# A change to a kernel

A Trainium2 kernel in raw Bass. Each change is traced through the code before it is run; then its result is given, and at the end why.

## The inputs

From the reference program:

~~~python
D_MODEL = 1024
BATCH = 1
SEQ = 512
DEPTH = 1
GRID_W = 64
MLA_HEADS = 8
MLA_NOPE = 64
MLA_ROPE = 32
MLA_V = 64
MLA_QK = MLA_NOPE + MLA_ROPE
Q_LORA = 256
KV_LORA = 128
MLA_WIDTH = MLA_HEADS * MLA_V
ROPE_THETA = 10000.0
Q_BLOCK = 128
NA_HEADS = 8
NA_DH = 64
NA_WIDTH = NA_HEADS * NA_DH
NA_KR_MAX = 8
NA_KC = 16
MIX_WIDTH = MLA_WIDTH + NA_WIDTH
OFF_CQ = 0
OFF_CKV = OFF_CQ + Q_LORA
OFF_KPE = OFF_CKV + KV_LORA
OFF_NA = OFF_KPE + MLA_ROPE
IN_COLS = OFF_NA + 3 * NA_WIDTH
N_GROUPS = 4
EXPERTS_PER_GROUP = 4
N_EXPERTS = N_GROUPS * EXPERTS_PER_GROUP
TOP_K_IN_GROUP = 2
D_EXPERT = 256
EPS = 1e-6
kernel_name = 'hybrid_mla_natten_hiermoe_encoder'
_drawn_inputs = setup_inputs
def setup_inputs(seed: int = 0) -> dict:
    key = jax.random.key(seed)
    ks = jax.random.split(key, 24)
    L, D = DEPTH, D_MODEL
    f32 = jnp.float32
    def nrm(k, shape, scale):
        return jax.random.normal(k, shape, f32) * scale
    def gain(k, shape):
        return 1.0 + 0.05 * jax.random.normal(k, shape, f32)
    return {
        'x': jax.random.normal(ks[0], (BATCH, SEQ, D), f32),
        'g_mix_norm': gain(ks[1], (L, D)),
        'w_in': nrm(ks[2], (L, D, IN_COLS), D ** -0.5),
        'g_q_a': gain(ks[3], (L, Q_LORA)),
        'w_q_b': nrm(ks[4], (L, Q_LORA, MLA_HEADS * MLA_QK), Q_LORA ** -0.5),
        'g_kv_a': gain(ks[5], (L, KV_LORA)),
        'w_kv_b': nrm(ks[6], (L, KV_LORA, MLA_HEADS * (MLA_NOPE + MLA_V)), KV_LORA ** -0.5),
        'g_mla_q': gain(ks[7], (L, MLA_QK)),
        'g_mla_k': gain(ks[8], (L, MLA_QK)),
        'g_na_q': gain(ks[9], (L, NA_DH)),
        'g_na_k': gain(ks[10], (L, NA_DH)),
        'na_rpb': nrm(ks[11], (L, NA_HEADS, 2 * NA_KR_MAX - 1, 2 * NA_KC - 1), 0.1),
        'g_mla_out': gain(ks[12], (L, MLA_WIDTH)),
        'g_na_out': gain(ks[13], (L, NA_WIDTH)),
        'w_out': nrm(ks[14], (L, MIX_WIDTH, D), MIX_WIDTH ** -0.5),
        'g_ffn_norm': gain(ks[15], (L, D)),
        'w_router_group': nrm(ks[16], (L, D, N_GROUPS), D ** -0.5),
        'b_router_group': nrm(ks[17], (L, N_GROUPS), 0.01),
        'w_router_expert': nrm(ks[18], (L, D, N_EXPERTS), D ** -0.5),
        'b_router_expert': nrm(ks[19], (L, N_EXPERTS), 0.01),
        'w_gate': nrm(ks[20], (L, N_EXPERTS, D, D_EXPERT), D ** -0.5),
        'w_up': nrm(ks[21], (L, N_EXPERTS, D, D_EXPERT), D ** -0.5),
        'w_down': nrm(ks[22], (L, N_EXPERTS, D_EXPERT, D), D_EXPERT ** -0.5),
    }
def setup_inputs(seed=0):
    import zlib
    import numpy as np
    out = dict(_drawn_inputs(seed))
    spreads = {}
    factors = {'b_router_group': 16.044, 'b_router_expert': 8.0}
    for name, (base, spread) in spreads.items():
        noise = np.random.default_rng([zlib.crc32(name.encode()), seed]).standard_normal(out[name].shape)
        drawn = base * np.exp(spread * noise) if base else spread * noise
        out[name] = __import__('jax').numpy.asarray(drawn.astype(out[name].dtype))
    for name, factor in factors.items():
        out[name] = (out[name] * factor).astype(out[name].dtype)
    return out
~~~

## The kernel

This version passes the check below. Parts that the changes do not touch are left out, as marked.

~~~python
import math
import numpy as np
import concourse.bass as bass
from concourse import mybir
from contextlib import ExitStack
P = 128
SEQ, D_MODEL = 512, 1024
T = SEQ // P
KD = D_MODEL // P
GRID_W = 64
ROWS = SEQ // GRID_W
TCOLS = GRID_W // T
ROPE_BASE = 10000.0
H = 8
NOPE, ROPE, DV = 64, 32, 64
QK = NOPE + ROPE
# ... lines 17 to 19 left out
NAW = H * DH
# ... lines 21 to 27 left out
WIN = [(max(P * t - HALF, 0), min(P * t + P + HALF, SEQ)) for t in range(T)]
G, EPG = 4, 4
E = G * EPG
# ... lines 31 to 37 left out
NROW = R_BIAS + G + E
TOP = 2
CAP, BLK = 96, 32
ITEMS = E * CAP // P
EXTRA = TOP * SEQ // (CAP + 1)
FAR = 1 << 20
RING = 5
# ... lines 45 to 52 stand in the diff
    ALU = mybir.AluOpType
    ACT = mybir.ActivationFunctionType
    i32, u32 = mybir.dt.int32, mybir.dt.uint32
    AX = mybir.AxisListType
    ctx = ExitStack()
    with ctx:
        def sem(name):
            return ctx.enter_context(nc.semaphore(name))
# ... lines 61 to 63 left out
        def at(kb, *shape, parts=P):
            n = math.prod(shape)
            a = arena[0:parts, int(kb * KB):int(kb * KB) + n]
            if len(shape) == 2:
                return a.rearrange("p (a b) -> p a b", a=shape[0])
            if len(shape) == 3:
                return a.rearrange("p (a b c) -> p a b c", a=shape[0], b=shape[1])
            return a
        rope_cos, rope_sin = at(146.5, T, ROPE), at(203.5, T, ROPE)
        x_sb = at(0, T, D_MODEL)
# ... lines 74 to 85 left out
        wkvb_sb = at(99, H * (NOPE + DV))
        lat = at(103, T, LAT)
# ... lines 88 to 94 stand in the diff
        v_sb = at(171, T, H * DV)
        rb = at(187, H, 256)
# ... lines 97 to 101 left out
        PT = [at(199, 4, P), at(201, 4, P)]
        s_bias = [at(90.5, 256), at(91.5, 256)]
        o_lat = at(110, T, NAW)
        o_na = at(155, 2, NAW)
# ... lines 106 to 119 stand in the diff
        hidT = [at(144, 2, P), at(145, 2, P)]
        y_sb = [at(110, D_MODEL), at(114, D_MODEL), at(136, D_MODEL)]
        route = at(118, T, P)
# ... lines 123 to 130 stand in the diff
        def sm(*shape):
            n = math.prod(shape)
            a = small[:, pos[0]:pos[0] + n]
            pos[0] += n
            if len(shape) == 2:
                a = a.rearrange("p (a b) -> p a b", a=shape[0])
            if len(shape) == 3:
                a = a.rearrange("p (a b c) -> p a b c", a=shape[0], b=shape[1])
            return a
        cols = sm(NCOL)
        rows = sm(NROW)
# ... lines 142 to 146 left out
        rs_na = sm(2, T, H)
        ms_qk = sm(T, 3, H)
        rs_qk = sm(T, 3, H)
        mhalf = sm(32)
        kpr = sm(T, ROPE)
# ... lines 152 to 159 stand in the diff
        most_i = sm(1).bitcast(i32)
        x_number = sm(EXTRA)
        x_expert = sm(EXTRA).bitcast(i32)
        counts = sm(E)
        nmax = sm(2, H)
# ... lines 165 to 167 left out
        rs_x1 = sm(T)
        ms_o = sm(2, T)
        rs_o = sm(2, T)
        bank = [ctx.enter_context(nc.psum_tensor(f"bank{i}", [P, 512], fp32)) for i in range(8)]
        TPB = [bank[0], bank[1]]
        MMB = bank[2:6]
        SB = [bank[2], bank[3]]
        RB = [bank[4], bank[4], bank[4], bank[2]]
        OB = [bank[4], bank[5]]
        GU = [bank[2], bank[3]]
        YR = [[bank[4], bank[5]], [bank[6], bank[7]]]
        YB = [bank[6], bank[7]]
# ... lines 180 to 201 left out
        s_x1sq, s_h2s, s_lg, s_lgr = sem("x1_squared"), sem("h2_ready"), sem("logits_ready"), sem("logits_read")
        s_var, s_root = sem("variance_ready"), sem("root_ready")
        s_k, s_zeros, s_zero = sem("constants_in"), sem("zeros_ready"), sem("slots_zeroed")
        s_pick, s_exps, s_sel = sem("tops_ready"), sem("top_exps_ready"), sem("choice_ready")
        s_rank, s_cnt, s_slot = sem("ranks_ready"), sem("ranks_read"), sem("slots_ready")
        s_counted, s_countr = sem("experts_counted"), sem("expert_counts_read")
        s_most, s_extra, s_final = sem("most_ready"), sem("extra_experts_ready"), sem("final_slots_ready")
        s_disp, s_over = sem("rows_dispatched"), sem("overflow_dispatched")
        s_wgu = [sem(f"w_gate_up_in{r}") for r in range(RING)]
        s_wdn = [sem(f"w_down_in{r}") for r in range(RING)]
        s_xg = [sem(f"item_rows_in{r}") for r in range(3)]
        s_tt, s_te = sem("expert_transposed"), sem("expert_transposes_read")
# ... lines 214 to 221 stand in the diff
        NA_TURN[30] = ("mixa", 0, 0)
        SIDE_TURNS = {1: [("mixa", 1, 0)], 3: [("mixa", 2, 0)], 5: [("mixb", 0, 0)], 7: [("mixa", 3, 0)],
# ... lines 224 to 237 left out
        def bank_read(p):
            kind, t, h = order[p]
# ... lines 240 to 252 left out
        product = {key: n for n, key in enumerate(products)}
# ... lines 254 to 260 left out
                    13: ("b", 2, 0), 14: ("b", 2, 1)}
        groups = list(GROUP_AT.values()) + [("b", T - 1, 0), ("b", T - 1, 1)]
# ... lines 263 to 270 stand in the diff
            return 2 * g + b if g < 2 else 3 * g - 2 + b if g <= LAST else 3 * g + b
        def turn_h(g):
            return 3 * g + 6 if g < LAST - 1 else 2 * LAST + g + 2 if g <= LAST else 3 * g + 2
        def loads_of(g):
            return [(4 * g + b) // 3 if g < ITEMS else E + g - ITEMS for b in range(4)]
# ... lines 276 to 301 left out
        def _(sp):
            sp.dma_start(x_sb[:, 0, :], x[0]).then_inc(s_x[0], 16)
# ... lines 304 to 306 left out
            for t in range(1, T):
                sp.dma_start(x_sb[:, t, :], x[t]).then_inc(s_x[t], 16)
            sp.dma_start(w_k.rearrange("p k n -> p (k n)"), w_in_k).then_inc(s_win[1], 16)
            sp.dma_start(wqb_sb, w_qb.rearrange("(k p) n -> p k n", p=P)).then_inc(s_wqb, 16)
            sp.dma_start(wkvb_sb, w_kvb).then_inc(s_wkvb, 16)
            sp.dma_start(w_q.rearrange("p k n -> p (k n)"), w_in_q).then_inc(s_win[2], 16)
            sp.dma_start(w_v.rearrange("p k n -> p (k n)"), w_in_v).then_inc(s_win[3], 16)
            base = RPB_PAD + (RPB_R // 2) * RPB_C + (KC // 2 - 1)
            first = RPB_N + 2 * RPB_PAD - base - RB_RUN
            for h in range(H):
                src = bass.AP(tensor=rpb_d.tensor, offset=first - h * RPB_R * RPB_C,
                              ap=[[1, TCOLS], [RPB_C, ROWS], [1, RB_RUN]])
# ... lines 319 to 327 stand in the diff
            def load_gu(n, e):
                sp.dma_start(w_gu[n % RING].rearrange("p (q k) f -> p q (k f)", q=4),
                             row(w_gu_d, e)).then_inc(s_wgu[n % RING], 16)
            def load_dn(n, e):
                sp.dma_start(w_dn[n % RING], row(w_dn_d, e)).then_inc(s_wdn[n % RING], 16)
            def row(w, e):
                return (w[e:e + 1] if isinstance(e, int) else w[bass.ds(e, 1)]).rearrange("o q p f -> p (o q) f")
            def expert(n):
                if n < E:
                    return n
                sp.wait_ge(s_extra, 1)
                return sp.value_load(x_expert[0:1, n - E:n - E + 1], min_val=0, max_val=E - 1)
            sp.wait_ge(s_tp, turn["q", T - 1, 1] + 1)
            load_wo(0)
            sp.dma_start(w_r_sb, w_r).then_inc(s_wr, 16)
            sp.dma_start(konst, consts_d).then_inc(s_k, 16)
            load_dn(0, 0)
            sp.wait_ge(s_mm, NAV + T)
            load_wo(1)
            load_gu(0, 0)
            sp.wait_ge(s_S, MU)
            load_gu(1, 1)
            for half in range(2):
                sp.wait_ge(s_pv[half], MU // 2)
            load_dn(1, 1)
            sp.wait_ge(s_y, group["a", T - 1, 1] + 1)
            load_gu(3, 3)
            sp.wait_ge(s_S, 2 * MU)
            load_dn(3, 3)
            load_dn(4, 4)
            sp.wait_ge(s_mx, 2 * MU)
            load_gu(2, 2)
            for half in range(2):
                sp.wait_ge(s_pv[half], MU)
            load_dn(2, 2)
            sp.wait_ge(s_y, len(groups))
            load_gu(4, 4)
            for t in range(T):
                sp.wait_ge(s_x1, group["b", t, 1] + 1)
                sp.dma_start(out[t], x_sb[:, t, :]).then_inc(s_out, 16)
            for g in range(LAST):
                for n in range(RING, E + 1):
                    if last_item(n - RING) == g:
                        sp.wait_ge(s_gu, g + 1)
                        load_gu(n, expert(n))
                for n in range(RING, E + 1):
                    if last_item(n - RING) == g - 1:
                        sp.wait_ge(s_dn, 2 * g)
                        load_dn(n, expert(n))
            def extra_sp(g):
                n = E + g - ITEMS
                sp.wait_ge(s_dn, 2 * g)
                e = expert(n)
# ... lines 381 to 386 stand in the diff
            sp.wait_ge(s_add[LAST % 3], added_before(LAST) + 16)
        @block.gpsimd
        def _(pool):
            n = [0]
            def link(ins):
                n[0] += 1
                ins.then_inc(c_pool, 1)
                pool.wait_ge(c_pool, n[0])
# ... lines 395 to 397 left out
            def inverse_root_of(ms, rs):
                link(nc.gpsimd.tensor_scalar(ms, ms, EPS, None, ALU.add))
                nc.gpsimd.tensor_tensor(rs, ms, mhalf[:, 0:1], ALU.pow).then_inc(s_root, 1)
            link(nc.gpsimd.memset(ident, 1.0))
            nc.gpsimd.affine_select(out=ident, in_=ident, compare_op=ALU.is_equal, fill=0.0, base=0,
# ... lines 403 to 409 stand in the diff
            def square(i, dst, src, evacs):
                pool.wait_ge(s_mme, evacs)
                if i >= 2:
                    pool.wait_ge(s_sqf, i - 1)
                nc.gpsimd.tensor_tensor(dst, src, src, ALU.mult).then_inc(s_sqr, 1)
# ... lines 415 to 433 left out
            for w, (name, buf) in enumerate((("nak", nak), ("naq", naq))):
                for t in range(T):
# ... lines 436 to 442 stand in the diff
                v = bm[kind].rearrange("p h (c r) -> p h c r", r=ROWS)
                for lo, hi in ((0, min(nj, RPB_C - off)), (min(nj, RPB_C - off), nj)):
                    if lo < hi:
                        src = bass.AP(tensor=rb.tensor, offset=rb.offset + RB_RUN - 1 - off - lo,
                                      ap=[list(rb.ap[0]), [256, H], [-1, hi - lo], [-RPB_C, ROWS]])
# ... lines 448 to 458 left out
                pool.wait_ge(s_osq, half * T + t + 1)
                inverse_root_of(ms_o[:, half, t:t + 1], rs_o[:, half, t:t + 1])
# ... lines 461 to 484 stand in the diff
            x1_root(0)
            out_root(1, 1)
# ... lines 487 to 490 left out
            out_root(1, 3)
            dispatch(1)
# ... lines 493 to 524 stand in the diff
                add(g + 2, 0)
                added(g + 1, 1)
                added(g + 2, 0)
                add(g + 2, 1)
            added(LAST - 1, 1)
# ... lines 530 to 536 left out
        def _(act):
            act.dma_start(cols, cols_d).then_inc(s_cols, 16)
            act.dma_start(rows, rows_d.to_broadcast([P, NROW])).then_inc(s_rows, 16)
# ... lines 540 to 542 left out
            def link(ins):
                n[0] += 1
                ins.then_inc(c_act, 1)
                act.wait_ge(c_act, n[0])
# ... lines 547 to 550 left out
            def projection(name, t, dst, width):
# ... lines 552 to 554 left out
                nc.scalar.activation(dst[:, t, :], product_bank(i)[:, 0:width], ACT.Copy,
                                     scale=rs_x[:, t:t + 1]).then_inc(s_mme, 1)
# ... lines 557 to 569 left out
            def qk_turned(t):
                for w, (dst, col) in enumerate(((kT, C_KG), (qT, C_QG))):
                    for b in range(2):
                        p = turn[("k", "q")[w], t, b]
                        act.wait_ge(s_tp, p + 1)
                        nc.scalar.activation(dst[:, 4 * b:4 * b + 4, t * P:(t + 1) * P],
                                             TPB[p % 2][0:QK, :].rearrange("p (a b) -> p a b", a=4), ACT.Copy,
                                             scale=cols[0:QK, col:col + 1]).then_inc(s_tpa[p % 2], 1)
            def na_turned(name, t):
# ... lines 579 to 581 left out
                nc.scalar.activation(dst[:, :, t * P:(t + 1) * P],
                                     TPB[p % 2][:, :].rearrange("p (a b) -> p a b", a=4), ACT.Copy,
                                     scale=cols[:, col:col + 1]).then_inc(s_tpa[p % 2], 1)
            def out_squares(half, t):
                act.wait_ge(s_oe, half * T + t + 1)
                nc.scalar.activation(junk[:, 0:NAW] if half else scrap, o_na[:, t % 2, :] if half else o_lat[:, t, :], ACT.Square,
                                     scale=NAW ** -0.5, accum_out=ms_o[:, half, t:t + 1]).then_inc(s_osq, 1)
            def x1_squares(t):
                act.wait_ge(s_x1, group["b", t, 1] + 1)
                link(nc.scalar.activation(junk, x_sb[:, t, :], ACT.Square, scale=D_MODEL ** -0.5,
                                          accum_out=ms_x1[:, t:t + 1]))
# ... lines 593 to 599 stand in the diff
                nc.scalar.activation(r[:, 68:72], r[:, 0:G], ACT.Exp, bias=r[:, 73:74],
                                     accum_out=r[:, 72:73])
# ... lines 602 to 635 left out
            for n_ in range(MU):
                t, h = divmod(n_, H)
                u = MU + n_
                lo, hi = WIN[t]
# ... lines 640 to 660 left out
            h2_rows(2)
            top_exps(2)
# ... lines 663 to 689 stand in the diff
                                     scale=tag_sb[:, g, 1:2]).then_inc(s_ya, 1)
# ... lines 691 to 700 stand in the diff
            left_y(LAST)
            def extra_act(g):
# ... lines 703 to 706 left out
        def _(dve):
            n = [0]
            def link(ins):
                n[0] += 1
                ins.then_inc(c_dve, 1)
                dve.wait_ge(c_dve, n[0])
            dve.wait_ge(s_cols, 16)
            link(nc.vector.tensor_scalar(cols[:, C_QG:C_QG + 1], cols[:, C_QG:C_QG + 1], QK ** -0.5, None, ALU.mult))
            nc.vector.tensor_scalar(cols[:, C_NQ:C_NQ + 1], cols[:, C_NQ:C_NQ + 1], DH ** -0.5, None,
                                    ALU.mult).then_inc(s_gc, 1)
            def with_gain(dst, key, blocks, col):
                p = turn[key]
                dve.wait_ge(s_tp, p + 1)
                nc.vector.tensor_tensor(dst, TPB[p % 2][:, 0:blocks * P].rearrange("p (a b) -> p a b", a=blocks),
                                        cols[:, col:col + blocks].unsqueeze(2).to_broadcast([P, blocks, P]),
                                        ALU.mult).then_inc(s_tpe[p % 2], 1)
# ... lines 723 to 726 left out
            for t in range(T):
                dve.wait_ge(s_sqr, t + 1)
                for j, (a, b) in enumerate(((0, Q_LORA), (Q_LORA, Q_LORA + KV_LORA), (Q_LORA + KV_LORA, LAT))):
                    last = nc.vector.tensor_reduce(ms_lat[:, t, j:j + 1], sq[t % 2][:, a:b], AX.X, ALU.add)
                last.then_inc(s_sqf, 1)
# ... lines 732 to 734 left out
            nc.vector.tensor_scalar(rs_lat, rs_lat, EPS, None, ALU.add).then_inc(s_var, 1)
            dve.wait_ge(s_root, root["lat", 0] + 1)
            for t in range(T):
                nc.vector.tensor_scalar(lat[:, t, 0:Q_LORA], lat[:, t, 0:Q_LORA], rs_lat[:, t, 0:1], None, ALU.mult)
                nc.vector.tensor_scalar(lat[:, t, Q_LORA:Q_LORA + KV_LORA], lat[:, t, Q_LORA:Q_LORA + KV_LORA],
                                        rs_lat[:, t, 1:2], None, ALU.mult).then_inc(s_latn, 1)
# ... lines 741 to 804 left out
            def side_turn(key):
                kind, t, b = key
# ... lines 807 to 812 left out
            def add_projected(key):
                kind, t, b = key
# ... lines 815 to 818 left out
                nc.vector.scalar_tensor_tensor(xh, YB[b][:, :], rs_o[:, half, t:t + 1], xh,
                                               ALU.mult, ALU.add).then_inc(s_x1, 1)
            def logits_out(t):
# ... lines 822 to 829 left out
                nc.vector.scalar_tensor_tensor(logits[:, t, :], RB[t][:, G:G + E], rs_x1[:, t:t + 1],
                                               rows[:, R_BIAS + G:R_BIAS + G + E], ALU.mult, ALU.add).then_inc(s_lgr, 1)
# ... lines 832 to 843 left out
                nc.vector.tensor_scalar(r[:, 75:76], em[:, 0:1], -1.0, None, ALU.mult).then_inc(s_pick, 1)
# ... lines 845 to 849 left out
                nc.vector.tensor_tensor(sels[:, t, 0:E], r[:, 80:96], r[:, 96:112], ALU.add).then_inc(s_sel, 1)
            def chosen(t, k):
                return route[:, t, 80 + E * k:80 + E * (k + 1)]
            def ranks_out(t):
                early, slot, over = (sels[:, t, E * i:E * (i + 1)] for i in (1, 2, 3))
                dve.wait_ge(s_rank, t + 1)
                nc.vector.tensor_tensor(slot, RB[t][:, 32:32 + E], konst[:, K_BASE:K_BASE + E], ALU.add)
                nc.vector.tensor_scalar(over, RB[t][:, 32:32 + E], CAP - 0.5, float(FAR), ALU.is_gt, ALU.mult).then_inc(s_cnt, 1)
                dve.wait_ge(s_cnt, t + 1)
                link(nc.vector.tensor_tensor(early, slot, over, ALU.add))
                for k in range(TOP):
# ... lines 861 to 874 stand in the diff
            for u in range(MU + 1):
                if u < MU:
# ... lines 877 to 881 left out
                if u > 0:
# ... lines 883 to 892 left out
                    if u in (13, 14, 15, 16):
                        na_norm(1, u - 13)
# ... lines 895 to 902 stand in the diff
                lo, hi = WIN[t]
                kind = 0 if t == 0 else 2 if t == T - 1 else 1
                dve.wait_ge(s_S, MU + n + 1)
                dve.wait_ge(s_ex, MU + n - 1)
                nc.vector.tensor_tensor_reduce(out=s_bias[n % 2][:, 0:hi - lo], in0=SB[n % 2][:, 0:hi - lo],
# ... lines 908 to 913 left out
            for s in range(MU // 2):
# ... lines 915 to 923 left out
                for key in SIDE_TURNS.get(s, []):
                    side_turn(key)
# ... lines 926 to 933 stand in the diff
            add_projected(("b", T - 1, 0))
# ... lines 935 to 945 stand in the diff
                dve.wait_ge(s_countr, 1)
                link(nc.vector.tensor_scalar(x_tmp, counts, float(CAP), None, ALU.is_gt))
                for bound in range(CAP + P, SEQ, P):
                    link(nc.vector.scalar_tensor_tensor(x_tmp, counts, float(bound), x_tmp, ALU.is_gt, ALU.add))
# ... lines 950 to 962 left out
                nc.vector.tensor_copy(x_expert, x_number).then_inc(s_extra, 1)
            def slots_out():
# ... lines 965 to 968 left out
                link(nc.vector.tensor_tensor(over, over, x_adj.unsqueeze(1).to_broadcast([P, T, E]), ALU.mult))
                link(nc.vector.tensor_tensor(slot, slot, over, ALU.add))
                for k in range(TOP):
                    link(nc.vector.tensor_tensor(x_prod[:, :, k, :], route[:, :, 80 + E * k:80 + E * (k + 1)], slot, ALU.mult))
# ... lines 973 to 979 stand in the diff
                    dve.wait_ge(s_tt, n + 1)
                    if b == 0 and g >= 2:
                        dve.wait_ge(s_gu, g - 1)
                    nc.vector.tensor_tensor(xT[g % 2][:, 4 * b:4 * b + 4, :],
                                            (YR[1] if g == 1 else TPB)[b][:, :].rearrange("p (a b) -> p a b", a=4),
                                            cols[:, C_FFN + 4 * b:C_FFN + 4 * b + 4].unsqueeze(2)
                                            .to_broadcast([P, 4, P]), ALU.mult).then_inc(s_te, 1)
            def hidden(g):
                dve.wait_ge(s_sil, g + 1)
                if g >= 2:
                    dve.wait_ge(s_tt, turn_h(g - 2) + 1)
                nc.vector.tensor_tensor(hid[g % 2], sil[g % 2], GU[g % 2][:, F:2 * F], ALU.mult).then_inc(s_hid, 1)
            def hidden_read(g):
                n = turn_h(g)
                dve.wait_ge(s_tt, n + 1)
# ... lines 995 to 998 left out
            def right_y(g):
                dve.wait_ge(s_dn, 2 * g + 2)
                if g >= 3:
# ... lines 1002 to 1018 stand in the diff
                if g > 0:
# ... lines 1020 to 1034 stand in the diff
            passes(dve, extra_dve)
        @block.tensor
        def _(pe):
            def transposes(key, blocks):
# ... lines 1039 to 1041 left out
                for b, s in enumerate(blocks):
                    last = nc.tensor.transpose(TPB[p % 2][0:s.shape[-1], b * P:(b + 1) * P], s, ident)
                last.then_inc(s_tp, 1)
# ... lines 1045 to 1059 left out
            def projection_chunk(name, t, k, w, width):
                i = product[name, t]
                last = nc.tensor.matmul(product_bank(i)[:, 0:width], hT[:, k, t * P:(t + 1) * P], w[:, k, :],
                                        start=(k == 0), stop=(k == KD - 1))
                if k == KD - 1:
                    last.then_inc(s_mm, 1)
# ... lines 1066 to 1087 left out
            for t in range(T):
                pe.wait_ge(*bank_read(turn["lat", t, 0]))
                i = product["q0", t]
                for lo, hi, w in ((0, 512, "q"), (512, H * QK, "q"), (0, 512, "kv"), (512, H * (NOPE + DV), "kv")):
                    bank_free(i)
                    for k in ((0, 1) if w == "q" else (2,)):
                        rhs = wqb_sb[:, k, lo:hi] if w == "q" else wkvb_sb[:, lo:hi]
                        last = nc.tensor.matmul(product_bank(i)[:, 0:hi - lo], latT[:, k, t * P:(t + 1) * P], rhs,
# ... lines 1096 to 1170 left out
            def out_projection(key, part):
# ... lines 1172 to 1183 left out
                for k in (2 * part, 2 * part + 1):
                    last = nc.tensor.matmul(YB[b][:, :], src[:, k, :], w_o[half][:, k, b * 512:(b + 1) * 512],
# ... lines 1186 to 1188 left out
            def router(t):
# ... lines 1190 to 1196 left out
                for k in range(KD):
                    last = nc.tensor.matmul(RB[t][:, 0:G + E], h2T[t % 2][:, k, :], w_r_sb[:, k, :],
                                            start=(k == 0), stop=(k == KD - 1))
                last.then_inc(s_lg, 1)
            def ranks(t):
                pe.wait_ge(s_k, 16)
                pe.wait_ge(s_sel, t + 1)
                for i in range(t + 1):
                    last = nc.tensor.matmul(RB[t][:, 32:32 + E], konst[:, K_ONE:K_ONE + P] if i < t else konst[:, K_TRI:K_TRI + P],
# ... lines 1206 to 1260 left out
            for t in range(T):
                last = nc.tensor.matmul(bank[3][:, 0:E], konst[:, K_ONE:K_ONE + P], sels[:, t, 0:E],
                                        start=(t == 0), stop=(t == T - 1))
            last.then_inc(s_counted, 1)
            for p in (len(order) - 2, len(order) - 1):
                pe.wait_ge(*bank_read(p))
            def x_turns(g):
                into = YR[1] if g == 1 else TPB
                pe.wait_ge(s_xg[g % 3], 16 * (g // 3 + 1))
                for b in range(2):
                    if g >= 2:
# ... lines 1272 to 1278 stand in the diff
                if g == 0:
                    pe.wait_ge(s_cnt, T)
# ... lines 1281 to 1286 left out
                for k in range(KD):
                    for b, n in enumerate(loads_of(g)):
                        last = nc.tensor.matmul(GU[g % 2][BLK * b:BLK * (b + 1), :], xT[g % 2][:, k, BLK * b:BLK * (b + 1)],
                                                w_gu[n % RING][:, k, :], start=(k == 0), stop=(k == KD - 1))
                last.then_inc(s_gu, 1)
            def hid_turns(g):
                pe.wait_ge(s_hid, g + 1)
                for k in range(2):
                    last = nc.tensor.transpose(GU[g % 2][:, k * P:(k + 1) * P], hid[g % 2][:, k * P:(k + 1) * P], ident)
                last.then_inc(s_tt, 1)
            def down(g):
                pe.wait_ge(s_te, turn_h(g) + 1)
                if g >= 2:
                    pe.wait_ge(s_ya, g - 1)
# ... lines 1301 to 1303 left out
                for half in range(2):
                    for k in range(2):
                        for b, n in enumerate(loads_of(g)):
                            last = nc.tensor.matmul(YR[g % 2][half][BLK * b:BLK * (b + 1), :],
# ... lines 1308 to 1310 left out
                    last.then_inc(s_dn, 1)
# ... lines 1312 to 1327 left out
def kernel(**inputs):
# ... lines 1329 to 1342 left out
    rows = np.concatenate([
# ... lines 1344 to 1353 left out
    cos = np.stack([np.cos(ang), np.cos(ang)], axis=2).reshape(SEQ, ROPE)
    sin = np.stack([-np.sin(ang), np.sin(ang)], axis=2).reshape(SEQ, ROPE)
    rope = np.stack([tiled(cos.astype(f32)), tiled(sin.astype(f32))]).transpose(0, 2, 1, 3)
    p = np.arange(P, dtype=f32)
# ... lines 1358 to 1365 stand in the diff
    arrays = {
        "x": tiled(a["x"][0]), "cols": cols, "rows": rows, "rope": rope,
        "rpb": np.pad(a["na_rpb"].reshape(-1), RPB_PAD)[::-1], "consts": konst, "w_in_lat": by_part(0, LAT),
# ... lines 1369 to 1384 left out
~~~

## The check

Each version is built for the chip and then run in the instruction-level simulator with its race detector on. The run must end, and the outputs must be finite and agree with the reference within bounds. A version can fail by a data race, a semaphore race, a deadlock, NaN or inf, wrong values, a read of memory that it has not written, or a refusal by the build. The simulator fills memory that was never written with NaN and refuses most reads of bytes that still belong to an earlier tile. The race detector takes semaphore waits and drains, with what follows from them, as order. Queue order serves between TensorE's matmuls and transposes, except in the row-tile case below; on another engine it does not order a compute instruction's write after an earlier compute instruction's read, whatever the distance. It also counts as data races, when nothing orders them, two engines on one PSUM bank and 32-partition quadrant, reads included; two matmuls from different row tiles of one tiling mode into one bank and quadrant; and two Pool instructions in which different Q7 cores both read or both write the same 16 partitions, the cores being counted from each operand's start partition. A wait on an engine's compute instruction covers its earlier compute instructions. Most reads of SBUF or PSUM bytes last written under another tensor's name are refused, padding included.

## Change 1, to the kernel above

~~~diff
--- before.py
+++ after.py
@@ -45,8 +45,9 @@
 K_TRI, K_ONE, K_E, K_BASE, K_I = 0, P, 2 * P, 2 * P + E, 2 * P + 2 * E
 K_ROW = K_I + EXTRA
 K_CUT = K_ROW + T
-NK = K_CUT + 2 * ITEMS
+NK = K_CUT + 2 * ITEMS + 1
 TILES = ITEMS + EXTRA
+ROW = D_MODEL + 4
 def build(nc, x, cols_d, rows_d, rope_d, rpb_d, consts_d, w_in_lat, w_in_k, w_in_q, w_in_v, w_qb, w_kvb, w_out, w_r,
           w_gu_d, w_dn_d, out):
     fp32 = mybir.dt.float32
@@ -88,7 +89,7 @@
         latT = at(110, 3, SEQ)
         bm_n = [WIN[0][1] - WIN[0][0], WIN[1][1] - WIN[1][0], WIN[T - 1][1] - WIN[T - 1][0]]
         bm = [at(120, H, bm_n[0]), at(126, H, bm_n[1]), at(134, H, bm_n[2])]
-        zero = at(120, D_MODEL)
+        zero = at(119.9375, ROW)
         naq = at(147, T, NAW)
         nak = at(155, T, NAW)
         nav = at(163, T, NAW)
@@ -106,14 +107,14 @@
         mixTA = [at(140, 4, P), at(142, 4, P)]
         mixTB = at(144, 4, P)
         scrap = at(144, NAW)
-        h2s = [at(93 + 4 * t, D_MODEL) for t in range(T)]
+        h2s = [at(92.875 + 4.015625 * t, ROW) for t in range(T)]
         h2T = [at(147, KD, P), at(114, KD, P)]
         junk = at(151, D_MODEL)
         w_r_sb = at(88, KD, G + E)
         konst = at(89, NK)
         w_gu = [at(kb, KD, 2 * F) for kb in (16, 48, 120, 32, 64)]
         w_dn = [at(kb, 2, D_MODEL) for kb in (80, 171, 195, 179, 187)]
-        xg = [at(155, D_MODEL), at(159, D_MODEL), at(163, D_MODEL)]
+        xg = [at(154.9375 + 4.015625 * i, ROW) for i in range(3)]
         xT = [at(147, KD, P), at(167, KD, P)]
         sil = [at(140, F), at(141, F)]
         hid = [at(142, F), at(143, F)]
@@ -123,8 +124,8 @@
         sels = at(109, T, 64)
         x_end, x_start, x_tmp, x_adj = (at(92.5 + i / 16, E) for i in range(4))
         x_hit = at(152, EXTRA, E)
-        tag_sb = at(92.75, TILES, 2)
-        tag_row = at(88.65, 2, TILES).bitcast(i32)
+        tag_sb = at(153, TILES, 2)
+        tag_row = at(153.25, TILES, 2).bitcast(i32)
         x_prod = at(151, T, TOP, E)
         ident = at(203, P)
         pos = [0]
@@ -152,8 +153,6 @@
         rope_tmp = at(136, H * ROPE)
         kpe_tmp = sm(ROPE)
         logits = sm(T, E)
-        tags = sm(T, TOP, 2)
-        tag_fill = sm(2 * TILES)
         slots = [sm(T, TOP).bitcast(i32) for _ in range(2)]
         slot_f = sm(3, T, TOP)
         most = sm(1)
@@ -214,8 +213,7 @@
         s_gu, s_sil, s_hid = sem("gate_up_ready"), sem("silu_ready"), sem("hidden_ready")
         s_dn, s_ya, s_yv = sem("down_ready"), sem("y_left_copied"), sem("y_right_copied")
         s_add = [sem(f"y{r}_added_to_out") for r in range(3)]
-        s_fill, s_wts, s_tagged, s_tag, s_tok = (sem("tag_fill_ready"), sem("weights_ready"), sem("tags_dispatched"),
-                                                 sem("tags_in"), sem("tag_rows_ready"))
+        s_wts, s_tag = sem("row_tags_ready"), sem("tile_tags_ready")
         c_act, c_dve, c_pool = sem("act_chain"), sem("dve_chain"), sem("pool_chain")
         MU = T * H
         NA_TURN = {18 + t: ("nak", t, 0) for t in range(T)} | {23 + t: ("naq", t, 0) for t in range(T)}
@@ -263,8 +261,7 @@
         group = {key: n for n, key in enumerate(groups)}
         ROUTER_AT = {12: 0, 14: 1}
         RANKS_AT = {13: 0, 15: 1}
-        x_dram = nc.dram_tensor("slot_rows", ((ITEMS + EXTRA) * P, D_MODEL), fp32, kind="Internal").ap()
-        tag_dram = nc.dram_tensor("slot_tags", (TILES * P, 2), fp32, kind="Internal").ap()
+        x_dram = nc.dram_tensor("slot_rows", ((ITEMS + EXTRA) * P, ROW), fp32, kind="Internal").ap()
         out_rows = out.rearrange("t p d -> (t p) d")
         LAST = ITEMS
         def turn_x(g, b):
@@ -319,9 +316,7 @@
                 sp.dma_start(rb[:, h, 0:RB_RUN], src).then_inc(s_rb, 16)
             sp.wait_ge(s_zeros, 1)
             sp.dma_start(x_dram.rearrange("(r p) d -> p r d", p=P),
-                         zero.unsqueeze(1).to_broadcast([P, ITEMS + EXTRA, D_MODEL])).then_inc(s_zero, 16)
-            sp.wait_ge(s_fill, 1)
-            sp.dma_start(tag_dram.rearrange("(p r) c -> p (r c)", p=P), tag_fill).then_inc(s_zero, 16)
+                         zero.unsqueeze(1).to_broadcast([P, ITEMS + EXTRA, ROW])).then_inc(s_zero, 16)
             def load_wo(half):
                 sp.dma_start(w_o[half], w_out[4 * half * P:4 * (half + 1) * P].rearrange("(k p) n -> p k n", p=P))\
                     .then_inc(s_wo[half], 16)
@@ -381,6 +376,7 @@
                 load_gu(n, e)
                 load_dn(n, e)
                 sp.wait_ge(s_tt, turn_x(g - 3, 1) + 1)
+                sp.wait_ge(s_tag, g - 2)
                 sp.dma_start(xg[g % 3], x_dram[g * P:(g + 1) * P, :]).then_inc(s_xg[g % 3], 16)
             passes(sp, extra_sp)
             sp.wait_ge(s_out, 16 * T)
@@ -403,7 +399,6 @@
                                     pattern=[[-1, P]], channel_multiplier=1).then_inc(s_id, 1)
             link(nc.gpsimd.memset(mhalf, -0.5))
             nc.gpsimd.memset(zero, 0.0).then_inc(s_zeros, 1)
-            nc.gpsimd.memset(tag_fill, float(FAR)).then_inc(s_fill, 1)
             for t in range(T):
                 pool.wait_ge(s_sqx, t + 1)
                 inverse_root_of(ms_x[:, t:t + 1], rs_x[:, t:t + 1])
@@ -436,7 +431,7 @@
                     square(3 * T + w * T + t, sq_qk[t % 2][:, 0:NAW], buf[:, t, :], mme_after(product[name, t]))
                 inverse_root((name, 0), flat(rs_na[:, w]), T * H)
             pool.wait_ge(s_rb, 16 * H)
-            pool.wait_ge(s_zero, 32)
+            pool.wait_ge(s_zero, 16)
             pool.wait_ge(s_tp, turn["q", T - 1, 1] + 1)
             for kind, off in ((0, HALF // ROWS), (1, 0), (2, 0)):
                 nj = bm_n[kind] // ROWS
@@ -461,24 +456,21 @@
             def x1_root(t):
                 pool.wait_ge(s_x1sq, t + 1)
                 inverse_root_of(ms_x1[:, t:t + 1], rs_x1[:, t:t + 1])
+            def send(t, k, at_slot, rows, done):
+                lo = 2 * k
+                nc.gpsimd.indirect_dma_start(
+                    out=bass.AP(tensor=x_dram.tensor, offset=0, ap=[[2, (ITEMS + EXTRA) * P * (ROW // 2) - D_MODEL // 2],
+                                                                    [1, D_MODEL + 2]]),
+                    out_offset=bass.IndirectOffsetOnAxis(ap=at_slot[:, t, k:k + 1], axis=0),
+                    in_=h2s[t][:, lo:lo + D_MODEL + 2], in_offset=None,
+                    bounds_check=rows * P * (ROW // 2) - D_MODEL // 2 - 1, oob_is_err=False).then_inc(done, 16)
             def dispatch(t):
-                pool.wait_ge(s_zero, 32)
+                pool.wait_ge(s_zero, 16)
                 pool.wait_ge(s_h2s, t + 1)
+                pool.wait_ge(s_wts, t + 1)
                 pool.wait_ge(s_slot, t + 1)
                 for k in range(TOP):
-                    nc.gpsimd.indirect_dma_start(
-                        out=x_dram, out_offset=bass.IndirectOffsetOnAxis(ap=slots[0][:, t, k:k + 1], axis=0),
-                        in_=h2s[t], in_offset=None,
-                        bounds_check=ITEMS * P - 1, oob_is_err=False).then_inc(s_disp, 16)
-            def dispatch_tags(t, of, done, rows):
-                for k in range(TOP):
-                    nc.gpsimd.indirect_dma_start(
-                        out=tag_dram, out_offset=bass.IndirectOffsetOnAxis(ap=of[:, t, k:k + 1], axis=0),
-                        in_=tags[:, t, k, :], in_offset=None,
-                        bounds_check=rows * P - 1, oob_is_err=False).then_inc(done, 16)
-            def early_tags(t):
-                pool.wait_ge(s_wts, t + 1)
-                dispatch_tags(t, slots[0], s_tagged, ITEMS)
+                    send(t, k, slots[0], ITEMS, s_disp)
             for t in range(T):
                 out_root(0, t)
             out_root(1, 0)
@@ -493,32 +485,32 @@
             x1_root(3)
             dispatch(2)
             dispatch(3)
-            for t in range(T):
-                early_tags(t)
-            pool.wait_ge(s_final, 1)
-            for t in range(T):
+            def overflow(t):
+                pool.wait_ge(s_final, 1)
                 for k in range(TOP):
-                    nc.gpsimd.indirect_dma_start(
-                        out=x_dram, out_offset=bass.IndirectOffsetOnAxis(ap=slots[1][:, t, k:k + 1], axis=0),
-                        in_=h2s[t], in_offset=None,
-                        bounds_check=(ITEMS + EXTRA) * P - 1, oob_is_err=False).then_inc(s_over, 16)
-                dispatch_tags(t, slots[1], s_over, TILES)
+                    send(t, k, slots[1], ITEMS + EXTRA, s_over)
             pool.wait_ge(s_out, 16 * T)
             def add(g, run):
                 pool.wait_ge(s_ya, g + 1)
                 pool.wait_ge(s_yv, g + 1)
-                pool.wait_ge(s_tok, 1 if g < ITEMS else 2)
+                pool.wait_ge(s_tag, g + 1)
                 nc.gpsimd.indirect_dma_start(
-                    out=out_rows, out_offset=bass.IndirectOffsetOnAxis(ap=tag_row[:, run, g:g + 1], axis=0),
+                    out=out_rows, out_offset=bass.IndirectOffsetOnAxis(ap=tag_row[:, g, run:run + 1], axis=0),
                     in_=y_sb[g % 3], in_offset=None,
                     bounds_check=SEQ - 1, oob_is_err=False, compute_op=ALU.add).then_inc(s_add[g % 3], 16)
             def added(g, run):
                 pool.wait_ge(s_add[g % 3], added_before(g) + 16 * (run + 1))
             for g in range(0, ITEMS, 3):
                 add(g, 0)
+                if g == 0:
+                    overflow(0)
+                    overflow(1)
                 added(g, 0)
                 add(g, 1)
                 add(g + 1, 0)
+                if g == 0:
+                    overflow(2)
+                    overflow(3)
                 added(g, 1)
                 added(g + 1, 0)
                 add(g + 1, 1)
@@ -593,7 +585,7 @@
                 act.sem_inc(s_x1sq, 1)
             def h2_rows(t):
                 act.wait_ge(s_root, root["x1", t] + 1)
-                nc.scalar.activation(h2s[t], x_sb[:, t, :], ACT.Copy, scale=rs_x1[:, t:t + 1]).then_inc(s_h2s, 1)
+                nc.scalar.activation(h2s[t][:, 2:2 + D_MODEL], x_sb[:, t, :], ACT.Copy, scale=rs_x1[:, t:t + 1]).then_inc(s_h2s, 1)
             def top_exps(t):
                 act.wait_ge(s_pick, t + 1)
                 r = route[:, t, :]
@@ -663,27 +655,24 @@
             x1_squares(T - 1)
             h2_rows(T - 1)
             top_exps(T - 1)
-            nc.scalar.activation(junk[:, 1023:1024], junk[:, 1023:1024], ACT.Silu)
+            nc.scalar.activation(junk[:, 0:1], junk[:, 0:1], ACT.Silu)
             def load_x(g):
+                if g >= 3:
+                    act.wait_ge(s_tt, turn_x(g - 3, 1) + 1)
+                    act.wait_ge(s_tag, g - 2)
                 nc.scalar.dma_start(xg[g % 3], x_dram[g * P:(g + 1) * P, :]).then_inc(s_xg[g % 3], 16)
             act.wait_ge(s_disp, 16 * TOP * T)
             for g in range(3):
                 load_x(g)
-            act.wait_ge(s_tt, turn_x(0, 1) + 1)
             load_x(3)
             def silu(g):
                 act.wait_ge(s_gu, g + 1)
                 if g >= 2:
                     act.wait_ge(s_hid, g - 1)
                 nc.scalar.activation(sil[g % 2], GU[g % 2][:, 0:F], ACT.Silu).then_inc(s_sil, 1)
-            def load_tags(lo, hi):
-                nc.scalar.dma_start(tag_sb[:, lo:hi, :],
-                                    tag_dram[lo * P:hi * P].rearrange("(g p) c -> p g c", p=P)).then_inc(s_tag, 16)
-            act.wait_ge(s_tagged, 16 * TOP * T)
-            load_tags(0, ITEMS)
             def left_y(g):
                 act.wait_ge(s_dn, 2 * g + 1)
-                act.wait_ge(s_tag, 16 if g < ITEMS else 32)
+                act.wait_ge(s_tag, g + 1)
                 if g >= 3:
                     act.wait_ge(s_add[g % 3], added_before(g))
                 nc.scalar.activation(y_sb[g % 3][:, 0:512], YR[g % 2][0][:, :], ACT.Copy,
@@ -691,10 +680,8 @@
             for g in range(LAST + 1):
                 silu(g)
                 if g + 4 <= LAST:
-                    act.wait_ge(s_tt, turn_x(g + 1, 1) + 1)
                     if g + 4 == LAST:
-                        act.wait_ge(s_over, 2 * 16 * TOP * T)
-                        load_tags(ITEMS, TILES)
+                        act.wait_ge(s_over, 16 * TOP * T)
                     load_x(g + 4)
                 if g > 0:
                     left_y(g - 1)
@@ -861,14 +848,17 @@
                     link(nc.vector.tensor_tensor_reduce(out=route[:, t, 112:128], in0=chosen(t, k), in1=early, scale=1.0,
                                                         scalar=0.0, op0=ALU.mult, op1=ALU.add,
                                                         accum_out=slot_f[:, 0, t, k:k + 1]))
-                nc.vector.tensor_copy(slots[0][:, t, :], slot_f[:, 0, t, :]).then_inc(s_slot, 1)
+                nc.vector.scalar_tensor_tensor(slots[0][:, t, :], slot_f[:, 0, t, :], float(ROW // 2),
+                                               konst[:, K_E:K_E + 2], ALU.mult, ALU.add).then_inc(s_slot, 1)
             def weights_out(t):
                 r = route[:, t, :]
                 dve.wait_ge(s_exps, t + 1)
                 link(nc.vector.tensor_scalar(r[:, 76:77], r[:, 74:75], 1.0, None, ALU.add))
                 link(nc.vector.tensor_tensor(r[:, 77:78], r[:, 76:77], r[:, 72:73], ALU.mult))
-                link(nc.vector.reciprocal(tags[:, t, 0, 1:2], r[:, 77:78]))
-                nc.vector.tensor_tensor(tags[:, t, 1, 1:2], tags[:, t, 0, 1:2], r[:, 74:75], ALU.mult).then_inc(s_wts, 1)
+                link(nc.vector.reciprocal(h2s[t][:, 1:2], r[:, 77:78]))
+                link(nc.vector.tensor_tensor(h2s[t][:, ROW - 1:ROW], h2s[t][:, 1:2], r[:, 74:75], ALU.mult))
+                nc.vector.tensor_copy(h2s[t][:, 0:1], konst[:, K_ROW + t:K_ROW + t + 1])
+                nc.vector.tensor_copy(h2s[t][:, ROW - 2:ROW - 1], konst[:, K_ROW + t:K_ROW + t + 1]).then_inc(s_wts, 1)
             for t in range(T):
                 qk_means(t)
                 qk_norm(t)
@@ -895,8 +885,6 @@
                     if u - 1 in NA_TURN and NA_TURN[u - 1][0] == "mixa":
                         side_turn(NA_TURN[u - 1])
             dve.wait_ge(s_k, 16)
-            for k in range(TOP):
-                link(nc.vector.tensor_copy(tags[:, :, k, 0], konst[:, K_ROW:K_ROW + T]))
             dve.wait_ge(s_bm, 1)
             def biased(n):
                 t, h = divmod(n, H)
@@ -926,8 +914,8 @@
                 if s in ROUTER_AT:
                     logits_out(ROUTER_AT[s])
                 if s in RANKS_AT:
+                    weights_out(RANKS_AT[s])
                     ranks_out(RANKS_AT[s])
-                    weights_out(RANKS_AT[s])
             attn_out(1, T - 1)
             side_turn(("mixb", T - 1, 0))
             logits_out(2)
@@ -935,11 +923,11 @@
             add_projected(("b", T - 1, 1))
             side_turn(("h2", T - 1, 0))
             side_turn(("h2", T - 1, 1))
+            weights_out(2)
             ranks_out(2)
-            weights_out(2)
             logits_out(T - 1)
+            weights_out(T - 1)
             ranks_out(T - 1)
-            weights_out(T - 1)
             def extras_out():
                 dve.wait_ge(s_counted, 1)
                 nc.vector.tensor_copy(counts, bank[3][:, 0:E]).then_inc(s_countr, 1)
@@ -973,7 +961,9 @@
                 link(nc.vector.tensor_reduce(slot_f[:, 1], x_prod, AX.X, ALU.add))
                 link(nc.vector.tensor_scalar(slot_f[:, 2], slot_f[:, 1], ITEMS * P - 0.5, float(FAR), ALU.is_lt, ALU.mult))
                 link(nc.vector.tensor_tensor(slot_f[:, 2], slot_f[:, 2], slot_f[:, 1], ALU.add))
-                nc.vector.tensor_copy(slots[1], slot_f[:, 2]).then_inc(s_final, 1)
+                nc.vector.scalar_tensor_tensor(slots[1], slot_f[:, 2], float(ROW // 2),
+                                               konst[:, K_E:K_E + 2].unsqueeze(1).to_broadcast([P, T, TOP]),
+                                               ALU.mult, ALU.add).then_inc(s_final, 1)
             def x_read(g):
                 for b in range(2):
                     n = turn_x(g, b)
@@ -1002,17 +992,19 @@
                     dve.wait_ge(s_add[g % 3], added_before(g))
                 nc.vector.tensor_scalar(y_sb[g % 3][:, 512:1024], YR[g % 2][1][:, :], tag_sb[:, g, 1:2], None,
                                         ALU.mult).then_inc(s_yv, 1)
-            def tag_rows(lo, hi):
-                dve.wait_ge(s_tag, 16 if lo == 0 else 32)
-                if lo == 0:
-                    for run in range(2):
-                        cut = konst[:, K_CUT + run * ITEMS:K_CUT + (run + 1) * ITEMS]
-                        last = nc.vector.tensor_tensor(tag_row[:, run, lo:hi], tag_sb[:, lo:hi, 0], cut, ALU.add)
-                else:
-                    last = nc.vector.tensor_copy(tag_row[:, 0, lo:hi], tag_sb[:, lo:hi, 0])
-                last.then_inc(s_tok, 1)
+            def tile_tags(g):
+                dve.wait_ge(s_xg[g % 3], 16 * (g // 3 + 1))
+                row = xg[g % 3]
+                link(nc.vector.tensor_tensor(tag_sb[:, g, :], row[:, 0:2], row[:, ROW - 2:ROW], ALU.add))
+                cut = konst[:, K_CUT + 2 * min(g, ITEMS - 1):K_CUT + 2 * min(g, ITEMS - 1) + 2]
+                if g >= ITEMS:
+                    cut = konst[:, K_CUT + 2 * ITEMS:K_CUT + 2 * ITEMS + 1].to_broadcast([P, 2])
+                nc.vector.tensor_tensor(tag_row[:, g, :], tag_sb[:, g, 0:1].to_broadcast([P, 2]), cut, ALU.add)\
+                    .then_inc(s_tag, 1)
             x_read(0)
+            tile_tags(0)
             x_read(1)
+            tile_tags(1)
             extras_out()
             for g in range(LAST + 1):
                 hidden(g)
@@ -1020,15 +1012,14 @@
                     right_y(g - 1)
                 if g + 2 <= LAST:
                     x_read(g + 2)
+                    tile_tags(g + 2)
                 hidden_read(g)
                 if g == 0:
                     slots_out()
-                    tag_rows(0, ITEMS)
-                if g == LAST - 1:
-                    tag_rows(ITEMS, TILES)
             right_y(LAST)
             def extra_dve(g):
                 x_read(g)
+                tile_tags(g)
                 hidden(g)
                 hidden_read(g)
                 right_y(g)
@@ -1272,7 +1263,7 @@
                         pe.wait_ge(s_te, turn_x(g - 1 if g > 2 else 0, b) + 1)
                     for i in range(4):
                         k = 4 * b + i
-                        last = nc.tensor.transpose(into[b][:, i * P:(i + 1) * P], xg[g % 3][:, k * P:(k + 1) * P], ident)
+                        last = nc.tensor.transpose(into[b][:, i * P:(i + 1) * P], xg[g % 3][:, 2 + k * P:2 + (k + 1) * P], ident)
                     last.then_inc(s_tt, 1)
             def gate_up(g):
                 pe.wait_ge(s_te, turn_x(g, 1) + 1)
@@ -1358,8 +1349,9 @@
     cut = BLK * (3 - p[:ITEMS] % 3)
     konst = np.concatenate([
         np.triu(np.ones((P, P), f32), 1), np.ones((P, P), f32), np.tile(p[:E], (P, 1)),
-        np.tile(CAP * p[:E], (P, 1)), np.tile(p[:EXTRA], (P, 1)), p[:, None] + P * p[:T],
-        FAR * (p[:, None] >= cut), FAR * (p[:, None] < cut)], axis=1).astype(f32)
+        np.tile(CAP * p[:E], (P, 1)), np.tile(p[:EXTRA], (P, 1)), p[:, None] + P * p[:T] - FAR,
+        FAR + FAR * np.stack([p[:, None] >= cut, p[:, None] < cut], axis=2).reshape(P, 2 * ITEMS),
+        np.full((P, 1), FAR)], axis=1).astype(f32)
     def by_expert(v, blocks):
         v = v.reshape(E, blocks, P, -1).transpose(0, 2, 1, 3).reshape(E, P, -1, D_MODEL)
         return v.transpose(0, 2, 1, 3)
~~~

### Trace

1. Hunks in order.
- Constants: `NK` gains 1; `ROW = D_MODEL + 4` = 1028.
- `zero` moves to 119.9375 with ROW columns. `h2s` starts at 92.875, `xg` at 154.9375, both with stride 4.015625. `tag_sb` and `tag_row` move to 153 and 153.25. `tags` and `tag_fill` go.
- Semaphores: five tag semaphores become `s_wts` and `s_tag`. `tag_dram` goes and `x_dram` is widened.
- SP: the tag fill goes; `extra_sp` also waits `s_tag`.
- Pool: `s_zero` threshold 16; `send` scatters row and tag together; overflow moves between the adds; `add` waits `s_tag`.
- Act: `h2_rows` writes columns 2..1025; the Silu warm-up moves; `load_x` carries the buffer waits.
- DVE: slots are scaled by 514 plus k; `weights_out` writes the tag columns and precedes `ranks_out`; `tile_tags` replaces `tag_rows`.
- PE reads `xg` from column 2. The host `konst` is re-laid.

2. Addresses in floats (256 per KB). h2s[0] is 23776..24804 and h2s[3] ends at 27888; `sels` starts at 27904. The x scratch ends at 92.75 KB = 23744. konst: 256+32+10+4+24+1 = 327 floats, so 89..90.28, below `s_bias` at 90.5. xg[0] is 39664..40692 and xg[2] ends at 42748; xT[1] starts at 42752. `tag_sb` is 44 floats from 39168, ending 39212; `tag_row` starts at 39232 and ends at 39276. `x_hit` ends at 152.625. None of these neighbours collide.

3. Do the new overlaps have an order? `junk` is 151..155, so it covers tag_sb, tag_row and the first 16 floats of xg[0]. Its last full writer is `x1_squares(T - 1)`, which goes through `link`, so Act waits for it before issuing `load_x(0)`. DVE writes tag_sb only after `dve.wait_ge(s_xg[g % 3], ...)`, which inherits that. The warm-up Silu now touches float 0 of junk, clear of xg[0]; `x_prod` at 151 is written in `slots_out` after `hidden(0)` waited on `s_sil`, an Act increment later than the warm-up.

4. `zero` now covers 119.9375..123.953, so its first 16 floats lie in `route[:, 3, 112:128]`. Could DVE write there while the zeroing DMA reads? Pool builds the bm tables only after `pool.wait_ge(s_zero, 16)`, and DVE passes `dve.wait_ge(s_bm, 1)` before the second half, where `logits_out` and `ranks_out` run. The increment of `s_bm` is in a left-out line, but its name and the bm overlay on `zero` put it after the build. Any early users of those 64 bytes are in left-out lines, as are those of the 128 bytes below 93.

5. Scatter arithmetic. Out AP is `[[2, N], [1, 1026]]` with N = 22·128·514 − 512 = 1446912. The last element is 2(N−1)+1025 = 2894847; the tensor holds 2816·1028 = 2894848. It fits exactly. Slot s, choice 0: index 514s, float 1028s, taking h2s 0..1025, so tag at 0..1 and row at 2..1025. Choice 1: index 514s+1, float 1028s+2, taking h2s 2..1027, so row at 2..1025 and tag at 1026..1027. The bound is rows·P·514 − 513, and the largest wanted index (rows·P − 1)·514 + 1 equals it. Refused slots carry FAR·514, about 5.39e8, which fits int32 and exceeds the bound. Valid indices stay below 2^24, so fp32 is exact.

6. Does the index step by the AP's own 2 elements? The access pattern says [step, count], with axis 0 stepping 2. How the builder forms the coefficient is not shown and the Trainium skill does not say. Read as the AP is written, it is right; this stays the largest residual doubt. Rows within one DMA are distinct, since slots are distinct, and intervals 1028 apart of length 1026 do not overlap.

7. Are all bytes of a tile written? Each row is first zeroed over 1028 columns, and dispatch waits `s_zero`. Sources: columns 0, 1, 1026 and 1027 come from `weights_out`, the middle from `h2_rows`; `dispatch` waits `s_h2s` and `s_wts` at t+1. In `weights_out` the reciprocal is linked before column 1 is read again, and the final increment covers the earlier copy. `konst` is behind `s_k`.

8. Tag decoding. A used row sums to token − FAR plus 0, and weight plus 0; an empty one to 0, 0. `cut` is FAR or 2·FAR, laid as 2g+run: the stack has shape (128,12,2), reshaped to 24, matching `K_CUT + 2 * g`. Used: token, or token + FAR, which `SEQ - 1` drops. Empty: at least FAR, dropped. For g = 12..21 the last column FAR gives the token. Weight multiplies y as before. `tag_row[:, g, run]` and its reader in `add` agree.

9. Semaphores for tiles. `s_tag` rises once per tile. Act's load_x(3) waits `s_tt` of tile 0 and `s_tag` 1; DVE reaches tile_tags(0) straight after x_read(0), needing only load_x(0) and PE. Middle, g = 5: load_x(9) waits s_tag 7, tile_tags(6), in DVE trip 4: this needs hidden(4) (silu(4) done), right_y(3) and x_read(6), whose load was issued in Act trip 2. Last, g = 8: load_x(12) waits s_tag 10 and `s_over` 128; tile_tags(9) is in DVE trip 7. Extra tile 13 on SP waits s_tag 11, long met. Both readers of xg, PE and DVE, are thus covered before reuse.

10. `s_over`: 4 overflows × 2 × 16 = 128 = `16 * TOP * T`. Pool issues overflow(0), (1) after add(0,0), which needs left_y(0) and right_y(0), and overflow(2), (3) after add(1,0), which needs left_y(1) and right_y(1). These come in trips 1 and 2, well before Act's wait in trip 8. `s_final` is raised in DVE trip 0, before right_y(0). No cycle appears.

11. Does `s_wts` in dispatch create one? dispatch(2) and (3) come after x1_root(3), the last Pool input Act needs for h2_rows(3). dispatch(1) needs top_exps(1), which precedes h2_rows(3). dispatch(0)'s neighbours on Pool and Act's top_exps(0) are in left-out lines; DVE already waited for the same `s_exps` at that spot. weights_out before ranks_out needs only `s_exps`, fed by `s_pick` from the earlier logits_out.

12. Overflow scatters target rows from ITEMS·P upward, while Act's loads of tiles 4..11 read lower rows. Tile 12 waits `s_over`, and extras follow it through `s_dn`. The indices, not queue order, separate these.

13. Operands: `row[:, 0:2]` and `row[:, ROW - 2:ROW]` both start at partition 0, so the Trainium skill's two-quadrant hang on VectorE does not arise. PE reads 2+k·128 up to 1026, inside ROW. The router scales its logits by `rs_x1`, so its transposes need no shift from `h2s`.

14. Nothing printed leads to a fault. The riskiest new access is the overlapping 2-element scatter; its extent and bound close exactly at `bounds_check=rows * P * (ROW // 2) - D_MODEL // 2 - 1`. Next is xg reuse, closed by `act.wait_ge(s_tag, g - 2)`. The forecast is a pass, with doubt left for the coefficient and for unseen early tenants of the shifted bytes.

Verdict before the run: it passes the check (chance of passing: 77 in 100).

### Result

The version was refused by the build.

~~~text
AssertionError: indirect_dma_start: the indexed AP [[2, 1446912], [1, 1026]] (in_ when in_offset is given, out when out_offset is given) must be contiguous. The chip reads each indexed row at base + index * (product of the sizes after the offset axis) and ignores the AP's strides. Index a contiguous view instead, for example flatten the tensor and multiply the indices by the real row stride.
  line 384, in build: @block.gpsimd
  line 481, in _: dispatch(0)
  line 473, in dispatch: send(t, k, slots[0], ITEMS, s_disp)
  line 461, in send: nc.gpsimd.indirect_dma_start(
~~~

## Trying a fix

The message refuses the `out` view in `send`, reached from `dispatch(0)`. In `[[2, 1446912], [1, 1026]]` each row has 1026 elements but the next starts 2 on, so it is not contiguous. The builder says that the chip ignores strides and multiplies an index by the sizes after axis 0. That product is 1026, while slots `514s + k` need 2: choice k of slot s starts at float `1028s + 2k`. Step 6 left this open; the change's overlapping `bass.AP` is the fault. A repair that keeps these indices needs a contiguous view with product 2, so pairs of floats: 22·128·514 = 1447424 of them. The indices and the limit `rows * P * (ROW // 2) - D_MODEL // 2 - 1` already count pairs and stay. `overflow` shares `send`; the scatter in `add` indexes the contiguous `out_rows`.

~~~diff
--- before.py
+++ after.py
@@ -460,6 +460,5 @@
                 lo = 2 * k
                 nc.gpsimd.indirect_dma_start(
-                    out=bass.AP(tensor=x_dram.tensor, offset=0, ap=[[2, (ITEMS + EXTRA) * P * (ROW // 2) - D_MODEL // 2],
-                                                                    [1, D_MODEL + 2]]),
+                    out=bass.AP(tensor=x_dram.tensor, offset=0, ap=[[2, (ITEMS + EXTRA) * P * (ROW // 2)], [1, 2]]),
                     out_offset=bass.IndirectOffsetOnAxis(ap=at_slot[:, t, k:k + 1], axis=0),
                     in_=h2s[t][:, lo:lo + D_MODEL + 2], in_offset=None,
~~~

The view is contiguous, its product is 2, and the bound still stops the last window of 1026 floats at the end of the tensor. The new risk is that the source has 1026 floats per partition where the indexed view has 2 per row. The message's advice to flatten suggests that the run length comes from the source, but no printed line shows it. Any early tenants of the shifted bytes at 92.875 and 119.9375 remain unseen. Chance of passing: 70 in 100.

The patched version passed the check.

The pass confirms that the build accepts the pair view and that the outputs agree with the reference, so the run length of 1026 taken from the source, which the forecast could only suppose, holds in the simulator; the patched version was not run on a chip. The patch cures the fault for the check. It gives up nothing of the change: one scatter still carries row and tag, with the same indices, bound and waits.

## Why change 1 failed

The rule comes from the builder's message: an indexed AP must be contiguous, since an index is multiplied by the sizes after the offset axis and the strides written in the AP are ignored. The length of a run is a separate matter from that product. Before the change `out=x_dram` with unscaled slots kept the rule, because one row was both the unit of the index and the run that was written.

On a chip. The build refuses this version, so no program exists and nothing reaches a chip.

The trace in hindsight. Step 6 met the deciding place and passed over it. It asked whether the index steps by the AP's own 2 elements, conceded that nothing shown settles this, and then accepted "Read as the AP is written, it is right".

The printed code gave a warning: the other indexed operands, `out_rows` and the former `x_dram` and `tag_dram`, are plain contiguous row views, where the leading stride equals the row size. Only the new one sets 2 against 1026. Comparing those two numbers shows that the result depends wholly on which of them multiplies the index.

The arithmetic of step 5, extent and bound included, recounts correctly for a factor of 2, and the patched version keeps its indices and its bound. What was missing was a view that gives that factor, so the forecast of a pass in step 14 rested on the doubt left open in step 6.

To carry over. When a change gives `indirect_dma_start` a hand-built indexed AP, check that it is contiguous, its offset-axis step equal to the product of the sizes after that axis, and that the indices count in that product.
